# A change to a kernel

A Trainium2 kernel in Tile. Each change is traced through the code before it is run; then its result is given, and at the end why.

## The inputs

From the reference program:

~~~python
D_MODEL = 1024
BATCH = 1
SEQ = 512
DEPTH = 2
DEC_BATCH = 1
DEC_SEQ = 512
PAST_LEN = 128
N_MIXERS = 4
BRANCH = 1024
PLE_DIM = 256
GRID_W = 64
EPS = 1e-6
FN_GROUPS = 8
FN_GDIM = BRANCH // FN_GROUPS
NA_HEADS = 32
NA_HDIM = BRANCH // NA_HEADS
NA_KH_MAX = 8
NA_KW = 16
NA_QCB = 16
NA_KCB = 32
MLA_HEADS = 8
MLA_NOPE = 128
MLA_ROPE = 64
MLA_V = BRANCH // MLA_HEADS
MLA_Q_LORA = 384
MLA_KV_LORA = 256
MLA_QBLOCK = 128
ROPE_THETA = 10000.0
HG_EXPAND = 128
HG_HEADS = BRANCH // HG_EXPAND
HG_DV = BRANCH // HG_HEADS
HG_CHUNK = 64
kernel_name = "hybrid_bidir_fnet_natten_mla_hgrn2"
_drawn_inputs = setup_inputs
def setup_inputs(seed: int = 0) -> dict:
    key = jax.random.key(seed)
    ks = iter(jax.random.split(key, 32))
    nrm = lambda shape, scale: jax.random.normal(next(ks), shape, jnp.float32) * scale
    gain = lambda shape: 1.0 + nrm(shape, 0.02)
    nA, nB, nC, nD = (len(range(m, DEPTH, N_MIXERS)) for m in range(N_MIXERS))
    D = D_MODEL
    return {
        "x_prompt": nrm((BATCH, SEQ, D), 1.0),
        "x_sample": nrm((DEC_BATCH, DEC_SEQ, D), 1.0),
        "p_prompt": nrm((DEPTH, BATCH, SEQ, PLE_DIM), 1.0),
        "p_sample": nrm((DEPTH, DEC_BATCH, DEC_SEQ, PLE_DIM), 1.0),
        "norm_g": gain((DEPTH, D)),
        "fn_w_in": nrm((nA, D, 2 * BRANCH), D ** -0.5),
        "fn_w_mix": nrm((nA, FN_GROUPS, FN_GDIM, FN_GDIM), FN_GDIM ** -0.5),
        "fn_w_out": nrm((nA, BRANCH, D), BRANCH ** -0.5),
        "na_w_in": nrm((nB, D, 4 * BRANCH), D ** -0.5),
        "na_rpb": nrm((nB, NA_HEADS, 2 * NA_KH_MAX - 1, 2 * NA_KW - 1), 0.1),
        "na_w_out": nrm((nB, BRANCH, D), BRANCH ** -0.5),
        "mla_w_in": nrm((nC, D, MLA_Q_LORA + MLA_KV_LORA + MLA_ROPE + BRANCH), D ** -0.5),
        "mla_g_q": gain((nC, MLA_Q_LORA)),
        "mla_w_uq": nrm((nC, MLA_Q_LORA, MLA_HEADS * (MLA_NOPE + MLA_ROPE)), MLA_Q_LORA ** -0.5),
        "mla_g_kv": gain((nC, MLA_KV_LORA)),
        "mla_w_ukv": nrm((nC, MLA_KV_LORA, MLA_HEADS * (MLA_NOPE + MLA_V)), MLA_KV_LORA ** -0.5),
        "mla_w_out": nrm((nC, BRANCH, D), BRANCH ** -0.5),
        "hg_w_in": nrm((nD, D, 5 * BRANCH), D ** -0.5),
        "hg_lb_raw": nrm((DEPTH, 2, BRANCH), 0.1),
        "hg_g_out": gain((nD, BRANCH)),
        "hg_w_out": nrm((nD, BRANCH, D), BRANCH ** -0.5),
        "ple_w": nrm((DEPTH, PLE_DIM, D), PLE_DIM ** -0.5),
        "ple_gate_w": nrm((DEPTH, D, D), D ** -0.5),
        "final_g": gain((D,)),
    }
def setup_inputs(seed=0):
    import zlib
    import numpy as np
    out = dict(_drawn_inputs(seed))
    spreads = {}
    factors = {'norm_g': 5.713, 'na_rpb': 8.0, 'final_g': 2.905}
    for name, (base, spread) in spreads.items():
        noise = np.random.default_rng([zlib.crc32(name.encode()), seed]).standard_normal(out[name].shape)
        drawn = base * np.exp(spread * noise) if base else spread * noise
        out[name] = jnp.asarray(drawn.astype(out[name].dtype))
    for name, factor in factors.items():
        out[name] = (out[name] * factor).astype(out[name].dtype)
    return out
~~~

## The kernel

This version passes the check below. Parts that the changes do not touch are left out, as marked.

~~~python
from contextlib import ExitStack
import numpy as np
import concourse.bass as bass
import concourse.tile as tile
from concourse import mybir
from concourse.masks import make_identity
from concourse._compat import with_exitstack
F32 = mybir.dt.float32
F32R = mybir.dt.float32r
AF = mybir.ActivationFunctionType
ALU = mybir.AluOpType
PSUM = bass.MemoryType.PSUM
DRAM = bass.MemoryType.DRAM
P = 128
KD = 8
TAIL = ((0, 512), (512, 256), (768, 256))
TOK = 512
NSEQ = 2
TT = NSEQ * TOK
NE, NO = 65, 63
NS = 258
EPS = 1e-6
MHB, PEB, SQB, SPS, LP, LV, LN, FOFF, PTB, O4B, STB, WHB, WRB = 1, 7, 3, 1, 4, 7, 8, 7, 3, 4, 3, 4, 3
QSCALE = 32.0 ** -0.5
PASSES = ((0, 0), (0, 1), (1, 0))
@with_exitstack
def kernel_body(ctx: ExitStack, tc: tile.TileContext, xT, pT0, pT1, gains, w_u, w_zk, w_l0, w_ple0,
                      w_mix, dft_c, dft_s, w_na, w_z, bias, w_l1, w_ple1, out):
    nc = tc.nc
    const = ctx.enter_context(tc.tile_pool(name="const", bufs=1))
    wraw = ctx.enter_context(tc.tile_pool(name="wraw", bufs=WRB))
    whl = ctx.enter_context(tc.tile_pool(name="whl", bufs=WHB))
    hap = ctx.enter_context(tc.tile_pool(name="hap", bufs=1))
    psum = ctx.enter_context(tc.tile_pool(name="psum", bufs=1, space=PSUM))
    dram = ctx.enter_context(tc.tile_pool(name="dram", bufs=1, space=DRAM))
    x2_d = [dram.tile([P, TT], F32, name=f"x2_d{k}") for k in range(KD)]
    yz_d = [dram.tile([P, TT], F32, name=f"yz_d{k}") for k in range(KD)]
    sz_d = [dram.tile([P, TT], F32, name=f"sz_d{u}") for u in range(2)]
    sm_d = [dram.tile([NSEQ, 4, TOK], F32, name=f"sm_d{k}") for k in range(KD)]
    rs_d = [dram.tile([NSEQ, 4, TOK], F32, name=f"rs_d{k}") for k in range(KD)]
    pp_d = [[dram.tile([P, TT], F32, name=f"pp_d{l}_{k}") for k in range(KD)] for l in range(2)]
    class Banks:
        def __init__(self, **groups):
            self.groups = {k: list(x) for k, x in groups.items()}
        def tile(self, shape, dt, name, tag, bufs=None):
            ring = self.groups[tag]
            ring.append(ring.pop(0))
            t = psum.tile([P, 512], dt, name=name, tag=f"b{ring[-1]}")
            if len(shape) == 2:
                return t
            return t.rearrange({3: "p (a b) -> p a b", 4: "p (a b c) -> p a b c"}[len(shape)],
                               **dict(zip("abc", shape[1:])))
    def ha(k, dt=F32R):
        return hap.tile([P, 2, TT], dt, name=f"ha{k}", tag=f"ha{k}")
    EW = 2
    YORD = (1, 2, 3, 4, 0, 5, 6, 7)
    KP, TPIN = (0, 1), "pva"
    BM = ((0, KD - 1), (0, KD - 1))
    LOE = "vgvvvgvgvgvgvgvgvgv"
    WFI, WSI = (4, 6, 8, 10, 12, 13), (5, 7, 9, 11, 13, 14)
    PLT = ("pp", "e00", "e01", "o0") * 2 + ("pp", "e00")
    PINS = "p"
    pins = set()
    class Engine:
        def __init__(self, name, eng):
            self.name, self.eng = name, eng
        def __getattr__(self, op):
            def issue(*args, **kw):
                ins = getattr(self.eng, op)(*args, **kw)
                if self.name in pins:
                    tc.keep_in_program_order(ins)
                return ins
            return issue
# ... lines 74 to 76 left out
    gain = const.tile([P, 3, KD], F32, name="gain")
    sp.dma_start(out=gain, in_=gains)
    ident = const.tile([P, P], F32, name="ident")
    make_identity(nc, ident)
    ones = const.tile([P, 2], F32, name="ones")
    g.memset(ones, 1.0)
    eps_t = const.tile([P, 1], F32, name="eps_t")
    g.memset(eps_t, EPS)
    dummy = const.tile([P, 1], F32, name="dummy")
    a.activation(out=dummy, in_=eps_t, func=AF.Sqrt)
    def split2(h, l, src, eng_l):
        a.copy(out=h, in_=src)
        eng_l.tensor_tensor(out=l, in0=src, in1=h.bitcast(F32), op=ALU.subtract)
    def split(hl, src, eng_l):
        split2(hl[:, 0], hl[:, 1], src, eng_l)
    def load_w(src):
        raw = wraw.tile([P, 512], F32, name="raw", tag="raw")
        sp.dma_start(out=raw, in_=src)
        return raw
    def weights(src, last=None):
        hls = []
        for i in range(2):
            raw = load_w(src[:, 512 * i:512 * (i + 1)])
            pool, tag = (last, "hlx") if last else (whl, "hl")
            hl = pool.tile([P, 2, 512], F32R, name="hl", tag=tag, bufs=2 if last else WHB)
            split(hl, raw, g)
            hls.append(hl)
        return hls
    def gemm_steps(ps, hl, rhs, ks=range(KD), first=None, last=None):
        first, last = ks[0] if first is None else first, ks[-1] if last is None else last
        for k in ks:
            for n, (wl, al) in enumerate(PASSES):
                mm(ps, hl[k // 4][:, wl, (k % 4) * P:(k % 4 + 1) * P], rhs(k, al),
                   start=(k == first and n == 0), stop=(k == last and n == 2))
            yield
    def gemm(ps, hl, rhs, ks=range(KD)):
        for _ in gemm_steps(ps, hl, rhs, ks):
            pass
    def stats_sums(srcs, n, pool, ps_pool, tag):
        nt = n // P
        ps = ps_pool.tile([P, 512], F32, name="st_ps", tag=tag)
        for i, src in enumerate(srcs):
            for j in range(nt):
                mm(ps[:, 2 * j:2 * j + 2], src[:, j * P:(j + 1) * P], ones, start=(i == 0 and j == 0),
                   stop=(i == len(srcs) - 1 and j == nt - 1), skip_group_check=True)
        rs = pool.tile([P, 4], F32, name="rs", tag="rs", bufs=2)[:, 0:nt]
        a.activation(out=rs, in_=ps[:, 0:2 * nt:2], func=AF.Sqrt, scale=1.0 / 1024.0, bias=eps_t)
        return rs
    def stats_rows(rs, n, pool):
        v.reciprocal(out=rs, in_=rs)
        return rs
    def stats_bcast(rw, n, ps_pool, tag):
        rb = ps_pool.tile([P, 512], F32, name="rb", tag=tag)
        for j in range(n // P):
            pe_.transpose(rb[:, j * P:(j + 1) * P], rw[:, j:j + 1].broadcast_to([P, P]), ident)
        return rb[:, 0:n]
    def sumsq(acc, k, x, n, pool, eng, hold=False, nb=2):
        if k == 0:
            a.activation(out=acc, in_=x, func=AF.Square)
            return None
        sq = pool.tile([P, TOK], F32, name="sq", tag="sq", bufs=nb)[:, 0:n]
        a.activation(out=sq, in_=x, func=AF.Square)
        if not hold:
            eng.tensor_tensor(out=acc, in0=acc, in1=sq, op=ALU.add)
        return sq
    def ple_units(l, ph, w, pool, psum, nb):
        n = 0
        for s in range(NSEQ):
            for uq in range(2):
                hl = w[uq]
                o = s * TOK
                for ui in range(4):
                    u = 4 * uq + ui
                    pe = pool.tile([P, TOK], F32, name="pe", tag="pe", bufs=nb)
# ... lines 151 to 156 left out
    def ple_gemm(*args):
        for _ in ple_units(*args):
            pass
    xs_ctx = ExitStack()
    xp = xs_ctx.enter_context(tc.tile_pool(name="xp", bufs=1))
    c1 = ExitStack()
    f1t = c1.enter_context(tc.tile_pool(name="f1t", bufs=1))
    ups = Banks(pp=(0,), e00=(1,), e01=(2,), o0=(3,), e10=(4,), e11=(5,), o1=(6,), n=(7,))
    def ups_tile(tag):
        return ups.tile([P, 512], F32, name=f"u_{tag}", tag=tag)
    f0_ctx = ExitStack()
    f0 = f0_ctx.enter_context(tc.tile_pool(name="f0", bufs=1))
    ph = [[f0.tile([P, TT], F32R, name=f"ph{k}{l}") for l in range(2)] for k in range(2)]
    accs = [f0.tile([P, TOK], F32, name=f"acc{s}") for s in range(NSEQ)]
    xk = [xp.tile([P, TT], F32, name=f"x{k}", tag=f"x{k}") for k in range(KD)]
    h0 = [ha(k) for k in range(KD)]
    def ple_psum(n):
        return ups_tile(PLT[n] if n < len(PLT) else "pp")
    pins.update("pv")
    pfs = {}
    def load_p(s):
        for k in range(2):
            pfs[k, s] = f0.tile([P, TOK], F32, name="pf", tag="f", bufs=4)
            sp.dma_start(out=pfs[k, s], in_=pT0[:, k, s * TOK:(s + 1) * TOK])
    def load_x(s):
        for k in range(KD):
            sp.dma_start(out=xk[k][:, s * TOK:(s + 1) * TOK], in_=xT[k, :, s * TOK:(s + 1) * TOK])
    raws = [load_w(w_ple0[0][:, 512 * i:512 * (i + 1)]) for i in range(2)]
    load_p(0)
    for i in range(2):
        raws.append(f0.tile([P, TOK], F32, name="h", tag="h", bufs=4))
# ... lines 188 to 191 left out
    def ple_split(s):
        o = s * TOK
        for k in range(2):
            split2(ph[k][0][:, o:o + TOK], ph[k][1][:, o:o + TOK], pfs[k, s], v)
    plw = [[], []]
    for i, raw in enumerate(raws):
        hl = whl.tile([P, 2, 512], F32R, name="hl", tag="hl")
        split(hl, raw, g)
        plw[i // 2].append(hl)
        if i == 1:
# ... lines 202 to 204 left out
    def ple0(n):
        s, u = n // 8, n % 8
        o, hl = s * TOK, plw[u // 4]
        pp = ples_ps.tile([P, 512], F32, name="u_pp", tag="p")
        ui = u % 4
        gemm(pp, [hl[ui // 2][:, :, (ui % 2) * 256:(ui % 2 + 1) * 256]], lambda k, al: ph[k][al][:, o:o + TOK], ks=range(2))
        return pp
    def ple_out(n, pp, eng):
        s, u = n // 8, n % 8
        pe = f0.tile([P, TOK], F32, name="pe", tag="pe", bufs=PEB)
        if eng is v:
            v.tensor_copy(out=pe, in_=pp)
        else:
            a.copy(out=pe, in_=pp)
        sp.dma_start(out=pp_d[0][u][:, s * TOK:(s + 1) * TOK], in_=pe)
    rbs = []
    def bcast(rw):
        rb = f0.tile([P, TOK], F32, name="rb", tag="rb", bufs=2)
        a.copy(out=rb, in_=stats_bcast(rw, TOK, st_ps, "r"))
        rbs.append(rb)
    hs, fs, wfs, whs = {}, {}, {}, {}
    def h_scale(k, s):
        o = s * TOK
        hs[k, s] = f0.tile([P, TOK], F32, name="h", tag="h", bufs=4)
        v.scalar_tensor_tensor(out=hs[k, s], in0=xk[k][:, o:o + TOK], scalar=gain[:, 0, k:k + 1], in1=rbs[s],
                               op0=ALU.mult, op1=ALU.mult)
    def h_fold(k, s):
        h = hs.pop((k, s))
        f = fs[k, s] = f0.tile([P, TOK], F32, name="f", tag="f", bufs=4)
        v.tensor_tensor(out=f[:, 1:256], in0=h[:, 1:256], in1=h[:, 511:256:-1], op=ALU.add)
        a.copy(out=f[:, 0:512:256], in_=h[:, 0:512:256])
        g.tensor_tensor(out=f[:, 257:512], in0=h[:, 1:256], in1=h[:, 511:256:-1], op=ALU.subtract)
    def h_hi(k, s):
        a.copy(out=h0[k][:, 0, s * TOK:(s + 1) * TOK], in_=fs[k, s])
    def h_lo(k, s, eng):
        o = s * TOK
        eng.tensor_tensor(out=h0[k][:, 1, o:o + TOK], in0=fs.pop((k, s)), in1=h0[k].bitcast(F32)[:, 0, o:o + TOK],
                          op=ALU.subtract)
    def z_split(k, eng):
        hl = whs["z", k] = whl.tile([P, 2, 512], F32R, name="hl", tag="hl")
        split(hl, load_w(w_zk[k]), eng)
    def w_fold(hf, k):
        raw = load_w(w_u[hf, k // 2, :, (k % 2) * 512:(k % 2 + 1) * 512])
        r4 = raw.rearrange("p (g c) -> p g c", g=4)
        wf = wfs[hf, k] = f1t.tile([P, 512], F32, name="wf", tag="wf", bufs=4)
        we = wf[:, 0:4 * NE].rearrange("p (g c) -> p g c", g=4)
        wo = wf[:, 4 * NE:].rearrange("p (g c) -> p g c", g=4)
        v.tensor_tensor(out=we[:, :, 1:64], in0=r4[:, :, 1:64], in1=r4[:, :, 127:64:-1], op=ALU.add)
        a.copy(out=we[:, :, 0:NE:64], in_=r4[:, :, 0:NE:64])
        g.tensor_tensor(out=wo, in0=r4[:, :, 1:64], in1=r4[:, :, 127:64:-1], op=ALU.subtract)
    def w_split(hf, k):
        hl = whs[hf, k] = whl.tile([P, 2, 512], F32R, name="hl", tag="hl")
        split(hl, wfs.pop((hf, k)), v)
# ... lines 258 to 260 left out
    def z_first(k, s, us=range(4)):
        o = s * TOK
        for u in us:
            if k == 0:
                zps[u, s] = zbank.tile([P, 512], F32, name="zf", tag=f"z{u}{s}")
            for n, (wl, al) in enumerate(PASSES):
                mm(zps[u, s], whs["z", k][:, wl, u * P:(u + 1) * P], h0[k][:, al, o:o + TOK],
                   start=(k == 0 and n == 0), stop=(k == KD - 1 and n == 2))
    def z_unfold(z, ps, pool):
        zo = pool.tile([P, 256], F32, name="zo", tag="zo", bufs=1)
        a.activation(out=zo[:, 0:255], in_=ps[:, 257:512], func=AF.Copy, scale=0.5)
        v.tensor_copy(out=z[:, 0:512:256], in_=ps[:, 0:512:256])
        v.scalar_tensor_tensor(out=z[:, 1:256], in0=ps[:, 1:256], scalar=0.5, in1=zo[:, 0:255],
                               op0=ALU.mult, op1=ALU.add)
        v.scalar_tensor_tensor(out=z[:, 511:256:-1], in0=ps[:, 1:256], scalar=0.5, in1=zo[:, 0:255],
                               op0=ALU.mult, op1=ALU.subtract)
        a.activation(out=z, in_=z, func=AF.Silu)
    zrs = []
    def z_out(u, s):
        if s == 0:
            zrs.append(xp.tile([P, TT], F32, name=f"zr{u}", tag=f"x{4 + u}"))
        a.copy(out=zrs[u][:, s * TOK:(s + 1) * TOK], in_=zps.pop((u, s)))
    def z_act(u, s):
        o = s * TOK
        if s == 0:
            zts.append(xp.tile([P, TT], F32, name=f"zt{u}", tag=f"x{u}"))
        z, r = zts[u][:, o:o + TOK], zrs[u][:, o:o + TOK]
        v.tensor_tensor(out=z[:, 1:256], in0=r[:, 1:256], in1=r[:, 257:512], op=ALU.add)
        g.tensor_tensor(out=z[:, 511:256:-1], in0=r[:, 1:256], in1=r[:, 257:512], op=ALU.subtract)
        a.activation(out=z[:, 0:512:256], in_=r[:, 0:512:256], func=AF.Silu)
        for c in (slice(1, 256), slice(257, 512)):
            a.activation(out=z[:, c], in_=z[:, c], func=AF.Silu, scale=0.5)
    def L(f, *x):
        return lambda: f(*x)
    accB = f0.tile([P, TOK], F32, name="accB")
    sqs, rws = {}, {}
    def square(k, s):
        x = xk[k][:, s * TOK:(s + 1) * TOK]
        if k == 1:
            a.activation(out=accB, in_=x, func=AF.Square)
        elif k in (3, 5):
            sumsq(accB, k, x, TOK, f0, g, nb=SQB)
        else:
            sqs[s] = sumsq(accs[s], k, x, TOK, f0, v, hold=(k == 7), nb=SQB)
    def stat(s):
        rws[s] = stats_rows(stats_sums([accs[s], accB, sqs[s]], TOK, f0, st_ps, "s"), TOK, f0)
# ... lines 307 to 359 left out
    def load_tables(cs, sgn):
        sp.dma_start(out=sgn, in_=dft_c[:, P:P + 1])
        for c in range(2):
            ct = f1t.tile([P, 2, NS], F32, name="ct", tag="wf", bufs=4)
            sp.dma_start(out=ct, in_=dft_s[c])
            split(cs[:, c], ct, v)
        dc = f1t.tile([P, P], F32, name="dc", tag="dc")
        sp.dma_start(out=dc, in_=dft_c[:, 0:P])
        return dc
    def load_mix(hf, dc, qp):
        mx = f1t.tile([P, 4, P], F32, name="mx", tag="wf", bufs=4)
        sp.dma_start(out=mx, in_=w_mix[:, 4 * hf:4 * hf + 4])
        q = ups_tile("pp").rearrange("p (a b) -> p a b", a=4)
        mm(q, dc, mx, start=True, stop=True)
        a.copy(out=qp[:, 0, 4 * hf:4 * hf + 4], in_=q)
        v.tensor_tensor(out=qp[:, 1, 4 * hf:4 * hf + 4], in0=q, in1=qp[:, 0, 4 * hf:4 * hf + 4].bitcast(F32),
                        op=ALU.subtract)
    eps_, ops_, nps_ = [], [], []
    def u_bank(hl, k, s, b, n):
        wl, al = PASSES[n]
        st, sp = k == 0 and n == 0, k == KD - 1 and n == 2
        o = s * TOK
        if b < 2:
            mm(eps_[s][b][:, 0:4 * NE], h0[k][:, al, o + b * P:o + (b + 1) * P], hl[:, wl, 0:4 * NE], start=st, stop=sp)
        elif s == NSEQ:
            mm(nps_[0][0:65, 0:4 * NE], h0[k][:, al, 256:769:8], hl[:, wl, 0:4 * NE], start=st, stop=sp)
        else:
            for t in range(2):
                mm(ops_[s][:, t * 4 * NO:(t + 1) * 4 * NO], h0[k][:, al, o + (2 + t) * P:o + (3 + t) * P],
                   hl[:, wl, 4 * NE:], start=(st and t == 0), stop=(sp and t == 1), skip_group_check=True)
    def u_step(hf, k):
        hl = whs.pop((hf, k))
        banks = [(s, b) for s in range(NSEQ) for b in range(3)] + [(NSEQ, 2)]
        if k in BM[hf]:
            order = [(s, b, n) for s, b in banks for n in range(3)]
        else:
            order = [(s, b, n) for n in range(3) for s, b in banks]
        for x in order:
            u_bank(hl, k, *x)
    ych = []
    gps = Banks(z=(0, 1), yp=(2, 3), g=(4, 5, 6, 7), w=(4, 5, 6, 7, 0, 1, 2, 3))
    with c1:
        for hf in range(2):
# ... lines 403 to 417 left out
            if hf == 0:
                f0_ctx.close()
                pins.clear()
                fa = c1.enter_context(tc.tile_pool(name="fa", bufs=1))
                cs = fa.tile([P, 2, 2, 2, NS], F32R, name="cs")
                qp = fa.tile([P, 2, 8, P], F32R, name="qp")
                sgn = fa.tile([P, 1], F32, name="sgn")
                f1 = c1.enter_context(tc.tile_pool(name="f1", bufs=1))
                ee = [f1.tile([P, 2, 2, 8 * NE], F32R, name=f"ee{s}") for s in range(NSEQ)]
                oo = [f1.tile([P, 2, 2, 8, P], F32R, name=f"oo{s}") for s in range(NSEQ)]
# ... lines 428 to 442 left out
            nq = f1t.tile([65, 2, 4, NE], F32R, name="nq", tag="wf", bufs=4)
# ... lines 444 to 450 left out
        f1z = c1.enter_context(tc.tile_pool(name="f1z", bufs=2))
        for gi in range(8):
            y = zts[gi] if gi < 4 else xp.tile([P, TT], F32, name=f"y{gi}", tag=f"x{gi}")
            ych.append(y)
            qm = f1z.tile([P, 2, P], F32R, name="qm", tag="qm", bufs=1)
            g.tensor_scalar(out=qm, in0=qp.bitcast(F32)[:, :, gi], scalar1=sgn, scalar2=None, op0=ALU.mult)
            for s in range(NSEQ):
                z = gps.tile([P, 512], F32, name="z", tag="z")
# ... lines 459 to 466 left out
                zh = f1z.tile([P, 2, NS], F32R, name="zh", tag="zh")
                a.copy(out=zh[:, 0], in_=z[:, 0:NS])
                v.tensor_tensor(out=zh[:, 1], in0=z[:, 0:NS], in1=zh[:, 0].bitcast(F32), op=ALU.subtract)
                yp = gps.tile([P, 512], F32, name="yp", tag="yp")
# ... lines 471 to 475 left out
                if gi < 4:
                    v.tensor_tensor(out=y[:, s * TOK:(s + 1) * TOK], in0=yp, in1=y[:, s * TOK:(s + 1) * TOK], op=ALU.mult)
                else:
                    a.copy(out=y[:, s * TOK:(s + 1) * TOK], in_=yp)
    def gps_tile(name):
        return gps.tile([P, 512], F32, name=name, tag="g", bufs=4)
    x1 = []
    x1h = []
    with tc.tile_pool(name="f2", bufs=1) as f2, tc.tile_pool(name="f2t", bufs=2) as f2t:
        yz = []
        for u in range(8):
            yz.append(f2.tile([P, 2, TT], F32R, name=f"yz{u}"))
        for u in range(4, 8):
            hl = weights(w_l0[u - 4])
            for s in range(NSEQ):
                o = s * TOK
                ps = gps.tile([P, 512], F32, name="zg", tag="w")
                gemm(ps, hl, lambda k, al: h0[k][:, al, o:o + TOK])
                z = f2t.tile([P, TOK], F32, name="zt", tag="zt")
                z_unfold(z, ps, f2t)
                v.tensor_tensor(out=z, in0=z, in1=ych[u][:, o:o + TOK], op=ALU.mult)
                split(yz[u][:, :, o:o + TOK], z, g)
                split(yz[u - 4][:, :, o:o + TOK], ych[u - 4][:, o:o + TOK], g)
        for u in range(8):
            hl = weights(w_l0[4 + u])
            xr = f2t.tile([P, TT], F32, name="xr", tag="xr")
            sp.dma_start(out=xr, in_=xT[u])
            x1k = xp.tile([P, TT], F32, name=f"x1{u}", tag=f"x{u}")
# ... lines 504 to 513 left out
    def gates(pool, l, wg, xh, emit, ready=lambda u: None):
        def load(u):
            hl = weights(wg[u], pool if u == 7 else None)
            pe = pool.tile([P, TT], F32, name="pg", tag="pg", bufs=3)
            sp.dma_start(out=pe, in_=pp_d[l][u])
            return hl, pe
        def block(u, o, n, mid=None, pre=None, root=True):
# ... lines 521 to 525 left out
            sg = pool.tile([P, TOK], F32, name="sg", tag="sg", bufs=2)[:, 0:n]
            a.activation(out=sg, in_=ps, func=AF.Sigmoid)
            if pre:
                pre()
            if u == 7 and root:
                a.activation(out=dummy, in_=ps[:, 0:1], func=AF.Sqrt, scale=0.0, bias=eps_t)
            v.tensor_tensor(out=sg, in0=sg, in1=pe[:, o:o + n], op=ALU.mult)
            emit(u, o, n, sg)
        ws = {0: load(0)}
# ... lines 535 to 546 left out
    with tc.tile_pool(name="f3", bufs=1) as f3:
        accs = [f3.tile([P, TOK], F32, name=f"bcc{s}") for s in range(NSEQ)]
        last = {}
        x2 = [f3.tile([P, TT], F32, name=f"x2{u}") for u in range(8)]
        def emit0(u, o, n, sg):
            dst = x2[u][:, o:o + TOK].rearrange("p (u r c) -> p r u c", u=8, r=8)
            i0 = sg.rearrange("p (r u c) -> p r u c", r=8, u=8)
            i1 = x1[u][:, o:o + TOK].rearrange("p (r u c) -> p r u c", r=8, u=8)
            v.tensor_tensor(out=dst[:, :, 1:8], in0=i0[:, :, 0:7], in1=i1[:, :, 0:7], op=ALU.add)
            last_add[0] = v.tensor_tensor(out=dst[:, :, 0], in0=i0[:, :, 7], in1=i1[:, :, 7], op=ALU.add).ins
            sumsq(accs[o // TOK], u, x2[u][:, o:o + TOK], TOK, f3, g)
            sp.dma_start(out=x2_d[u][:, o:o + TOK], in_=x2[u][:, o:o + TOK])
        h1 = [ha(k) for k in range(KD)]
        def finish0(o, n):
            rw = stats_rows(stats_sums([accs[o // TOK]], n, f3, gps, "z"), n, f3)
            yield
            rb = stats_bcast(rw, n, gps, "yp")
            yield
            for k in range(KD):
                h = f3.tile([P, TOK], F32, name="hb", tag="hb", bufs=5)
                v.scalar_tensor_tensor(out=h, in0=x2[k][:, o:o + TOK], scalar=gain[:, 1, k:k + 1], in1=rb,
                                       op0=ALU.mult, op1=ALU.mult)
                split(h1[k][:, :, o:o + TOK], h, g if k % 2 else v)
        block = gates(f3, 0, w_l0[12:20], x1h, emit0)
# ... lines 571 to 586 left out
        ph = [[xp.tile([P, TT], F32R, name=f"ph1{k}{l}", tag=f"x{2 * k + l}") for l in range(2)] for k in range(2)]
        for s in range(NSEQ):
            o = s * TOK
            for k in range(2):
                raw = load_w(pT1[:, k, o:o + TOK])
                split2(ph[k][0][:, o:o + TOK], ph[k][1][:, o:o + TOK], raw, g)
        ple_gemm(1, ph, [weights(w_ple1[q]) for q in range(2)], f3, lambda n: gps_tile("pp"), 4)
    xs_ctx.close()
    srcp = ctx.enter_context(tc.tile_pool(name="srcp", bufs=1))
    szs = {}
    src_tags = ["qh", "ql", "kh", "kl"]
    pre = {}
    def z_unit(u, sz, ps_pool, func, bufs):
        hl = pre.pop(u, None) or weights(w_z[u])
        szs[u] = sz
        for s in range(NSEQ):
            o = s * TOK
            ps = ps_pool.tile([P, 512], F32, name="zg1", tag="g", bufs=bufs)
            yield from gemm_steps(ps, hl, lambda k, al: h1[k][:, al, o:o + TOK])
            a.activation(out=sz[:, o:o + TOK], in_=ps, func=func)
    def sz_tile(u):
        return srcp.tile([P, TT], F32, name="sz", tag=src_tags[u % 4])
    with ExitStack() as c2:
        at = c2.enter_context(tc.tile_pool(name="at", bufs=1))
        gp = sp_ = tp = op_ = Banks(g=(4, 5, 6), s=(0, 1), t=(7,), o=(2, 3))
        vts = [at.tile([P, 4, 4, 65], F32R, name=f"vt{i}") for i in range(6)]
        qst = [at.tile([98, NSEQ, TOK], F32R, name=f"qst{h}") for h in range(4)]
        kst = [at.tile([98, NSEQ, TOK], F32R, name=f"kst{h}") for h in range(4)]
        for t in kst:
            g.memset(t.bitcast(F32)[96:98], 1.0)
        for t in vts:
            g.memset(t.bitcast(F32)[:, :, :, 64:65], 1.0)
        vt_of, vt_free = {}, list(range(6))
        def vt(c, s):
            return vts[vt_of[c, s]]
        def v_units(sc, s):
            hls = [weights(w_na[6 * sc + i]) for i in range(2)]
            hv = [[h.rearrange("p l (k c) -> p l k c", k=2) for h in x] for x in hls]
            if sc and s:
                vt_free.extend(vt_of[2 * sc - 2, r] for r in range(NSEQ))
            elif sc > 1:
                vt_free.extend(vt_of[2 * sc - 3, r] for r in range(NSEQ))
            for ci in range(2):
                vt_of[2 * sc + ci, s] = vt_free.pop(0)
            pss = [gp.tile([P, 512], F32, name="vg", tag="g") for b in range(2)]
            for kq in range(4):
                for b in range(2):
                    for q in range(2):
                        o = s * TOK + (2 * b + q) * P
                        for k in (2 * kq, 2 * kq + 1):
                            for n, (wl, al) in enumerate(PASSES):
                                mm(pss[b][:, q * 256:(q + 1) * 256], h1[k][:, al, o:o + P],
                                   hv[kq // 2][kq % 2][:, wl, k % 2], start=(q == 0 and k == 0 and n == 0),
                                   stop=(q == 1 and k == KD - 1 and n == 2), skip_group_check=True)
                        yield
            for b, ps in enumerate(pss):
                src = ps.rearrange("p (n i c) -> p i n c", n=8, i=2)
                dst = [vt(2 * sc + ci, s)[:, 2 * b:2 * b + 2].rearrange("p q h c -> p (q h) c") for ci in range(2)]
                for ci in range(2):
                    a.copy(out=dst[ci][:, :, 0:32], in_=src[:, ci])
                for ci in range(2):
                    v.tensor_tensor(out=dst[ci][:, :, 32:64], in0=src[:, ci], in1=dst[ci][:, :, 0:32].bitcast(F32), op=ALU.subtract)
        moves = {}
        done = {(-1, h) for h in range(4)}
        left = [1]
        def stack():
            for c, h, which in list(moves):
                if (c - 1, h) not in done:
                    continue
                if pins and left[0] == 0:
                    return
                left[0] -= 1
                for pt, src in enumerate(moves.pop((c, h, which))):
                    sp.dma_start(out=(qst, kst)[which][h].bitcast(F32)[32 * pt:32 * pt + 32],
                                      in_=src.bitcast(F32)[32 * h:32 * h + 32])
        def qk_units(c):
            for which in range(2):
                hl = weights(w_na[6 * (c // 2) + 2 + 2 * (c % 2) + which])
                nm = "qk"[which]
                for s in range(NSEQ):
                    o = s * TOK
                    ps = gp.tile([P, 512], F32, name="qg", tag="g")
                    yield from gemm_steps(ps, hl, lambda k, al: h1[k][:, al, o:o + TOK])
                    if s == 0:
                        sh, sl = (srcp.tile([P, NSEQ, TOK], F32R, name=nm + r, tag=nm + r) for r in "hl")
                    if which == 0:
                        de = ((slice(0, 448), slice(64, 512)), (slice(448, 512), slice(0, 64)))
                        for d, e in de:
                            a.activation(out=sh[:, s, d], in_=ps[:, e], func=AF.Copy, scale=QSCALE)
                        for d, e in de:
                            v.scalar_tensor_tensor(out=sl[:, s, d], in0=ps[:, e], scalar=QSCALE,
                                                   in1=sh[:, s, d].bitcast(F32), op0=ALU.mult, op1=ALU.subtract)
                    else:
                        a.copy(out=sh[:, s], in_=ps)
                        v.tensor_tensor(out=sl[:, s], in0=ps, in1=sh[:, s].bitcast(F32), op=ALU.subtract)
                for h in range(4):
                    moves[c, h, which] = ((sh, sh, sl), (sh, sl, sh))[which]
                if not pins:
                    stack()
        last_act = [None]
        o4s, sms, mxs, bts, pts, opss = {}, {}, {}, {}, {}, {}
        def scores(c, hh, s, pr):
            if s == 0 and pr == 0:
                bts[c, hh] = [at.tile([P, 6, P], F32, name=f"bt{r}", tag=f"bt{r}", bufs=2) for r in range(2)]
                for r in range(2):
                    nc.scalar.dma_start(out=bts[c, hh][r], in_=bias[4 * c + hh, :, 6 * r:6 * r + 6])
            if pr == 0:
                mxs[c, hh, s] = at.tile([P, 4], F32, name="m", tag="m", bufs=3)
            bt = bts[c, hh][0].rearrange("p (a b) k -> p a (b k)", b=2)
            qs, ks = qst[hh], kst[hh]
            ps = sp_.tile([P, 2, 256], F32, name="sps", tag="s")
            for jj in range(2):
                j = 2 * pr + jj
                if j < 3:
                    kr = ks[0:96, s, j * P:(j + 2) * P]
                else:
                    kr = ks[0:96, s].rearrange("p (t c) -> p t c", t=4)[:, 0:4:3]
                mm(ps[:, jj], qs[0:96, s, j * P:(j + 1) * P], kr, start=True, stop=True)
            yield
            for jj in range(2):
                j = 2 * pr + jj
                v.tensor_tensor_reduce(out=ps[:, jj], in0=ps[:, jj], in1=bt[:, (0, 1, 1, 2)[j]], scale=1.0, scalar=-3.4e38,
                                       op0=ALU.add, op1=ALU.max, accum_out=mxs[c, hh, s][:, j:j + 1])
            yield
        def maxima(c, hh, s):
            ps = sp_.tile([P, 512], F32, name="mps", tag="s")
            pe_.transpose(ps[0:4, 0:P], mxs.pop((c, hh, s)), ident)
            yield
            mh = at.tile([4, 2, P], F32R, name="mh", tag="mh", bufs=MHB)
            a.mul(out=mh[:, 0], in_=ps[0:4, 0:P], mul=-1.0)
            v.scalar_tensor_tensor(out=mh[:, 1], in0=ps[0:4, 0:P], scalar=-1.0, in1=mh[:, 0].bitcast(F32),
                                   op0=ALU.mult, op1=ALU.subtract)
            for l in range(2):
                sp.dma_start(out=qst[hh].bitcast(F32)[96 + l:97 + l, s].rearrange("l (j q) -> l j q", j=4),
                                  in_=mh.bitcast(F32)[:, l])
            yield
        plan = (((1, slice(0, 2)), (3, slice(2, 4))), ((2, slice(2, 0, -1)), (0, slice(0, 4, 3))))
        def probs(c, hh, s, pr):
            qs = qst[hh][:, s].rearrange("p (t c) -> p t c", t=4)
            ks = kst[hh][:, s]
            ps = tp.tile([P, 2, 2, P], F32, name="pps", tag="t")
            for i, (kt, qb) in enumerate(plan[pr]):
                mm(ps[:, i], ks[:, kt * P:(kt + 1) * P], qs[:, qb], start=True, stop=True)
            yield
            bt = bts[c, hh][1]
            bt = bt[:, 0:4].rearrange("p (a b) q -> p a b q", a=2) if pr == 0 else \
                bt.rearrange("p (a b) q -> p a b q", a=2)[:, :, 1:3]
            st = at.tile([P, 2, 2, P], F32, name="st", tag="st", bufs=STB)
            v.tensor_tensor(out=st, in0=ps, in1=bt, op=ALU.add)
            yield
            a.activation(out=st, in_=st, func=AF.Exp)
            hl = [at.tile([P, 2, 2, P], F32R, name=f"pt{r}", tag=f"pt{r}", bufs=PTB) for r in "hl"]
            pts[c, hh, s, pr] = hl
            a.copy(out=hl[0], in_=st)
            g.tensor_tensor(out=hl[1], in0=st, in1=hl[0].bitcast(F32), op=ALU.subtract)
            yield
        def values(c, hh, s, pr):
            if pr == 0:
                opss[c, hh, s] = op_.tile([P, 4, P], F32, name="ops", tag="o")
            ops = opss[c, hh, s]
            hl = pts.pop((c, hh, s, pr))
            for i, (kt, qb) in enumerate(plan[pr]):
                vst = vt(c, s)[:, kt, hh]
                qo, rev = (slice(1, 3), slice(None, None, -1)) if kt == 2 else (qb, slice(0, 2))
                for l in range(2):
                    mm(ops[0:65, qo], vst, hl[l][:, i, rev], start=(pr == 0 and i == 0 and l == 0),
                       stop=(pr == 1 and i == 1 and l == 1), skip_group_check=True)
            yield
            if pr == 0:
                yield
                yield
            del opss[c, hh, s]
            if hh == 0:
                o4s[c, s] = at.tile([P, TOK], F32, name="o4", tag="o4", bufs=O4B)
                sms[c, s] = at.tile([P, TOK], F32, name="sm", tag="sm", bufs=2)
            of = ops.rearrange("p a b -> p (a b)")
            oh = o4s[c, s][32 * hh:32 * hh + 32]
            last_act[0] = a.copy(out=oh, in_=of[32:64]).ins
            a.copy(out=sms[c, s][32 * hh:32 * hh + 1], in_=of[64:65])
            yield
            v.tensor_tensor(out=oh, in0=of[0:32], in1=oh, op=ALU.add)
            yield
        def sums_out(c, s):
            nc.scalar.dma_start(out=sm_d[c][s], in_=sms.pop((c, s))[0:P:32])
        def inverses(c):
            q, qy = (sp, sp) if c < 7 else (nc.scalar, nc.gpsimd)
            sm = at.tile([P, 32], F32, name="si", tag="si", bufs=2)
            nc.scalar.dma_start(out=sm, in_=sm_d[c].rearrange("s h (p t) -> (s h p) t", t=32))
            nc.vector.reciprocal(out=sm, in_=sm)
            q.dma_start(out=rs_d[c].rearrange("s h (p t) -> (s h p) t", t=32), in_=sm)
            rb = at.tile([P, NSEQ, TOK], F32, name="rb", tag="rb")
            for h in range(4):
                q.dma_start(out=rb[32 * h:32 * h + 32], in_=rs_d[c][:, h].unsqueeze(0).broadcast_to([32, NSEQ, TOK]))
            for s in range(NSEQ):
                o4 = o4s.pop((c, s))
                g.tensor_tensor(out=o4, in0=o4, in1=rb[:, s], op=ALU.mult)
                qy.dma_start(out=yz_d[c][:, s * TOK:(s + 1) * TOK], in_=o4)
        def prefetch():
            pre[6] = weights(w_z[6])
        def z_spill(u, then=None):
            hl = weights(w_z[u])
            if then:
                then()
            for s in range(NSEQ):
                o = s * TOK
                ps = gp.tile([P, 512], F32, name="zs", tag="g")
                yield from gemm_steps(ps, hl, lambda k, al: h1[k][:, al, o:o + TOK])
                sz = at.tile([P, 2, 2, P], F32, name="st", tag="st", bufs=STB).rearrange("p a b q -> p (a b q)")
                a.copy(out=sz, in_=ps)
                sp.dma_start(out=sz_d[u // 5][:, o:o + TOK], in_=sz)
        def fill(c):
            if c < 7:
                yield from qk_units(c + 1)
                if c < 6:
                    yield from v_units((c + 2) // 2, c % 2)
            if c == 6:
                yield from z_spill(0)
            if c == 7:
                for u in range(1, 5):
                    yield from z_unit(u, sz_tile(u), gp, AF.Copy, 3)
                yield from z_spill(5, prefetch)
        def chain(*gens):
            for x in gens:
                yield from x
        fills = chain(qk_units(0), v_units(0, 0), v_units(0, 1), *(fill(c) for c in range(8)))
        for _ in range(32 + 16 + 16 - FOFF):
            next(fills)
        pins.update("pv")
        steps = [(c, hh, s, pr) for c in range(8) for hh in range(4) for s in range(NSEQ) for pr in range(2)]
        def at_step(i, pr=None, hh=None):
            if 0 <= i < len(steps) and pr in (None, steps[i][3]) and hh in (None, steps[i][1]):
                return [steps[i]]
            return []
        def run(gens):
            for x in gens:
                next(x)
        ev = []
        for i in range(len(steps) + LN + 4):
            sc = [scores(*x) for x in at_step(i)]
            run(sc)
            run(ev)
            run(sc)
            next(fills, None)
            mx = [maxima(*x[:3]) for x in at_step(i - 1, 1)]
            run(mx)
            pb = [probs(*x) for x in at_step(i - LP)]
            run(pb)
            for x in at_step(i - LP, 1):
                if x[2] == 1:
                    done.add(x[:2])
            left[0] = i % 2
            stack()
            next(fills, None)
            run(mx)
            run(pb)
            run(ev)
            for x in at_step(i - LN, 1, 3):
                sums_out(x[0], x[2])
            for x in at_step(i - LN - 2, 1, 3):
                if x[2] == 1:
                    inverses(x[0])
            ev = [values(*x) for x in at_step(i - LV)]
            run(ev)
            next(fills, None)
            run(pb)
        run(ev)
        run(ev)
        for _ in fills:
            pass
        pins.clear()
    with ExitStack() as c3:
        fin = c3.enter_context(tc.tile_pool(name="fin", bufs=1))
        ft = c3.enter_context(tc.tile_pool(name="fint", bufs=2))
        yz = [None] * KD
        def yz_unit(u, pre):
            sz = szs[u]
            yk = fin.tile([P, 2, TT], F32R, name=f"yzk{u}", tag=f"yz{u}")
            yz[u] = yk
            for s in range(NSEQ):
                o = s * TOK
                if pre:
                    with tc.issue_after(last_act[0]):
                        a.activation(out=sz[:, o:o + TOK], in_=sz[:, o:o + TOK], func=AF.Silu)
                raw = ft.tile([P, TOK], F32, name="raw", tag="yr", bufs=3)
                sp.dma_start(out=raw, in_=yz_d[u][:, o:o + TOK])
                for d, e in ((slice(64, 512), slice(0, 448)), (slice(0, 64), slice(448, 512))):
                    v.tensor_tensor(out=sz[:, o + d.start:o + d.stop], in0=raw[:, e], in1=sz[:, o + d.start:o + d.stop], op=ALU.mult)
                split(yk[:, :, o:o + TOK], sz[:, o:o + TOK], (g, v)[s])
        def z_late(u, sz):
            for _ in z_unit(u, sz, gps, AF.Silu, 4):
                pass
        def sz_load(u):
            szs[u] = ft.tile([P, TT], F32, name=f"sz{u}", tag="pg", bufs=3)
            sp.dma_start(out=szs[u], in_=sz_d[u // 5])
        pins.add("s")
        z_late(6, ft.tile([P, TT], F32, name="sz6", tag="pg", bufs=3))
        pre[7] = weights(w_z[7])
        yz_unit(1, True)
        yz_unit(2, True)
        yz_unit(3, True)
        sz_load(0)
        z_late(7, sz_tile(0))
        pre["o", 0] = weights(w_l1[0])
        yz_unit(4, True)
        sz_load(5)
        yz_unit(0, True)
        yz_unit(5, True)
        pre["o", 1] = weights(w_l1[1])
        yz_unit(6, False)
        yz_unit(7, False)
        x3h = []
        og = {(u, s): gps_tile("og2") for u in range(2) for s in range(NSEQ)}
        for ks in (YORD[:5], YORD[5:]):
            for u in range(2):
                rows = [gemm_steps(og[u, s], pre["o", u], lambda k, al, o=s * TOK: yz[k][:, al, o:o + TOK], ks=ks,
                                   first=YORD[0], last=YORD[-1]) for s in range(NSEQ)]
                for k in ks:
                    for r in rows:
                        next(r)
        for u in range(8):
            hl = pre.pop(("o", u), None) or weights(w_l1[u])
            xr = ft.tile([P, TT], F32, name="xr2", tag="pg", bufs=3)
            sp.dma_start(out=xr, in_=x2_d[u])
            xk_ = ha(u)
            x3h.append(xk_)
            for s in range(NSEQ):
                o = s * TOK
                ps = og.pop((u, s), None)
                if u >= 2:
                    ps = gps_tile("og2")
                    gemm(ps, hl, lambda k, al: yz[k][:, al, o:o + TOK])
                v.tensor_tensor(out=xr[:, o:o + TOK], in0=ps, in1=xr[:, o:o + TOK], op=ALU.add)
                split(xk_[:, :, o:o + TOK], xr[:, o:o + TOK], v if u == 7 else g)
        pins.clear()
        acc = fin.tile([P, TT], F32, name="dcc")
        last = {}
        x4p = [fin.tile([P, 2, TT], F32, name=f"x4{j}", tag=f"yz{j}") for j in range(4)]
        rcs = fin.tile([P, 2, TT], F32, name="rcs", tag="yz4")[:, 0]
        x4 = [x4p[u // 2][:, u % 2] for u in range(8)]
        def recon(u):
            x = x3h[u].bitcast(F32)
            g.tensor_tensor(out=x4[u], in0=x[:, 0], in1=x[:, 1], op=ALU.add)
        def emit1(u, o, n, sg):
            d = x4[u][:, o:o + n]
            v.tensor_tensor(out=d, in0=sg, in1=d, op=ALU.add)
            if u == 7 and o == 768:
                last[o] = ft.tile([P, TOK], F32, name="sq", tag="sq", bufs=2)[:, 0:n]
                v.tensor_tensor(out=last[o], in0=d, in1=d, op=ALU.mult)
            else:
                last[o] = sumsq(acc[:, o:o + n], u, d, n, ft, g, hold=(u == 7))
            if u in KP:
                a.activation(out=d, in_=d, func=AF.Copy, scale=gain[:, 2, u:u + 1])
        rss, rbs1 = {}, {}
        def sums(o, n):
            rss[o] = stats_sums([acc[:, o:o + n], last[o]], n, ft, gps, "z")
        def rows(o, n):
            rss[o] = stats_rows(rss[o], n, ft)
        def bcast1(o, n):
            rb = stats_bcast(rss[o], n, gps, "yp")
            rbs1[o] = rb
        def copy1(o, n):
            rc = rcs[:, o:o + n]
            a.copy(out=rc, in_=rbs1[o])
            for k in KP:
                y = x4[k][:, o:o + n]
                g.tensor_tensor(out=y, in0=y, in1=rc, op=ALU.mult)
                store(o, n, k)
        def store(o, n, k):
            left1[o, k // 2] = left1.get((o, k // 2), 0) + 1
            if left1[o, k // 2] == 2:
                j = k // 2
                sp.dma_start(out=out[2 * j:2 * j + 2, :, o:o + n].rearrange("k p n -> p k n"), in_=x4p[j][:, :, o:o + n])
        left1 = {}
        def scale(o, n, ks):
            for k in ks:
                y = x4[k][:, o:o + n]
                v.scalar_tensor_tensor(out=y, in0=y, scalar=gain[:, 2, k:k + 1], in1=rbs1[o], op0=ALU.mult, op1=ALU.mult)
                store(o, n, k)
        KD1 = [k for k in (2, 3, 4, 5, 6, 7) if k not in KP]
        pins.add("g")
        block = gates(ft, 1, w_l1[8:16], x3h, emit1, recon)
        pins.update(TPIN)
        A, B, C = TAIL
        for u in (5, 6, 7):
            block(u, *A, root=False)
        block(5, *B)
        sums(*A)
        rows(*A)
        block(6, *B)
        bcast1(*A)
        copy1(*A)
        block(7, *B, root=False)
        scale(*A, KD1[0:2])
        block(5, *C)
        sums(*B)
        scale(*A, KD1[2:4])
        rows(*B)
        block(6, *C)
        scale(*A, KD1[4:])
        block(7, *C, mid=lambda: bcast1(*B), pre=lambda: copy1(*B))
        sums(*C)
        scale(*B, KD1[0:3])
        rows(*C)
        scale(*B, KD1[3:4])
        bcast1(*C)
        scale(*B, KD1[4:])
        copy1(*C)
        scale(*C, KD1)
        pins.clear()
def _units(w):
    k, n = w.shape[0] // P, w.shape[1] // P
    return w.reshape(k, P, n, P).transpose(2, 1, 0, 3).reshape(n, P, k * P)
def _ple(w):
    return _units(w).reshape(2, 4, P, 256).transpose(0, 2, 1, 3).reshape(2, P, 1024)
def _perm():
    t = np.arange(TOK)
    r, c = t // 64, t % 64
    pos = ((c // 8 + 1) % 8) * 64 + r * 8 + c % 8
    inv = np.empty(TOK, np.int64)
    inv[pos] = t
    return inv
def _tables():
    t = np.arange(256)[:, None]
    s = np.arange(NS)[None, :]
    ang = 2.0 * np.pi * ((t * s) % TOK) / TOK
    cos, sin = np.cos(ang), np.sin(ang)
    sin[:, 256] = 0.0
    sin[0] = 1.0 - 2.0 * (np.arange(NS) % 2)
    dft_s = np.stack([x.reshape(2, P, NS).transpose(1, 0, 2) for x in (cos, sin)]).astype(np.float32)
    c = np.arange(P)[:, None]
    ce, co = np.arange(NE)[None, :], np.arange(1, 64)[None, :]
    te = np.cos(2.0 * np.pi * ((c * ce) % P) / P) / 256.0
    to = -np.sin(2.0 * np.pi * ((c * co) % P) / P) / 256.0
    sg = np.where(np.arange(P) < NE, 1.0, -1.0)[:, None]
    dft_c = np.concatenate([te, to, sg], axis=1).astype(np.float32)
    return dft_s, dft_c
def _bias(rpb):
    ktc = ((56, 0), (8, 16), (24, 32), (40, 48))
    half = np.arange(2)[:, None, None]
    r = np.arange(8)[None, :, None]
    c8 = np.arange(8)[None, None, :]
    out = np.full((rpb.shape[0], P, 3, 256), -3.0e38, rpb.dtype)
    for ty, (j, kts) in enumerate(((0, (0, 1)), (1, (1, 2)), (3, (0, 3)))):
        qc = (16 * j + 8 * half + 0 * r + c8).reshape(P, 1)
        qr = (0 * half + r + 0 * c8).reshape(P, 1)
        kc = np.concatenate([(np.array(ktc[k])[:, None, None] + 0 * r + c8).reshape(P) for k in kts])[None, :]
        kr = np.concatenate([(0 * half + r + 0 * c8).reshape(P)] * 2)[None, :]
        win = np.clip(qc - 8, 0, 48)
        ok = (kc >= win) & (kc < win + 16)
        pq, pk = np.nonzero(ok)
        dr = (kr - qr + 7)[pq, pk]
        dc = (kc - qc + 15)[pq, pk]
        out[:, pq, ty, pk] = rpb[:, dr, dc]
    return out
def _layout(i):
    c = np.ascontiguousarray
    inv = _perm()
    xT = np.concatenate([i["x_prompt"][0].T, i["x_sample"][0].T], axis=1).reshape(KD, P, TT)
    pp, ps = i["p_prompt"], i["p_sample"]
    pT0 = np.concatenate([pp[0, 0].T, ps[0, 0].T], axis=1).reshape(2, P, TT).transpose(1, 0, 2)
    pT1 = np.concatenate([pp[1, 0][inv].T, ps[1, 0][inv].T], axis=1).reshape(2, P, TT).transpose(1, 0, 2)
    gains = np.concatenate([i["norm_g"], i["final_g"][None]], axis=0).reshape(3, KD, P).transpose(2, 0, 1)
    w_in = i["fn_w_in"][0]
    w_u = w_in[:, :1024].reshape(4, 2, P, 2, 512).transpose(3, 0, 2, 1, 4).reshape(2, 4, P, 1024)
    w_zk = w_in[:, 1024:1536].reshape(KD, P, 512)
    w_l0 = np.concatenate([_units(w_in[:, 1536:]), _units(i["fn_w_out"][0]), _units(i["ple_gate_w"][0])], axis=0)
    w_mix = i["fn_w_mix"][0].transpose(1, 0, 2)
    wn = i["na_w_in"][0]
    us = []
    qkvz = [wn[:, n * 1024:(n + 1) * 1024] for n in range(4)]
    qu, ku, zu = _units(qkvz[0]), _units(qkvz[1]), _units(qkvz[3])
    vw = qkvz[2].reshape(8 * P, 4, 2, 2, 2, 32).transpose(0, 1, 3, 4, 2, 5)
    vu = vw.reshape(2, 4, P, 4, 256).transpose(3, 0, 2, 1, 4).reshape(4, 2, P, 1024)
    for sc in range(4):
        us += [vu[sc, 0], vu[sc, 1]]
        for k in (2 * sc, 2 * sc + 1):
            us += [qu[k], ku[k]]
    w_l1 = np.concatenate([_units(i["na_w_out"][0]), _units(i["ple_gate_w"][1])], axis=0)
    dft_s, dft_c = _tables()
    bias = _bias(i["na_rpb"][0])
    b6 = bias.reshape(-1, P, 6, P)
    bias_t = np.stack([b6[:, :, n] for n in (1, 2, 3, 5, 0, 4)], axis=2).transpose(0, 3, 2, 1)
    return {
        "xT": c(xT), "pT0": c(pT0), "pT1": c(pT1), "gains": c(gains), "w_u": c(w_u), "w_zk": c(w_zk), "w_l0": c(w_l0),
        "w_ple0": c(_ple(i["ple_w"][0])), "w_mix": c(w_mix), "dft_c": dft_c, "dft_s": dft_s,
        "w_na": c(np.stack(us)), "w_z": c(zu), "bias": c(np.concatenate([b6, bias_t], axis=2)), "w_l1": c(w_l1), "w_ple1": c(_ple(i["ple_w"][1])),
    }
def kernel(**inputs):
# ... lines 1075 to 1078 left out
    for name, arr in _layout({k: np.asarray(x) for k, x in inputs.items()}).items():
        arrays[f"in_{name}_dram"] = arr
        args.append(nc.dram_tensor(f"in_{name}_dram", arr.shape, mybir.dt.from_np(arr.dtype), kind="ExternalInput").ap())
    args.append(nc.dram_tensor("out_0_dram", (KD, P, TT), F32, kind="ExternalOutput").ap())
# ... lines 1083 to 1094 left out
~~~

## The check

Each version is built for the chip and then run in the instruction-level simulator with its race detector on. The run must end, and the outputs must be finite and agree with the reference within bounds. A version can fail by a data race, a semaphore race, a deadlock, NaN or inf, wrong values, a read of memory that it has not written, or a refusal by the build. The simulator fills memory that was never written with NaN and refuses most reads of bytes that still belong to an earlier tile. Tile gives a tile its slot at its first write; tiles of one tag take their slots in the order in which the code first writes them, while other ready work may be reordered; a deadlock over slots is found when the kernel is built. The race detector takes semaphore waits and drains, with what follows from them, as order. Queue order serves between TensorE's matmuls and transposes, except in the row-tile case below; on another engine it does not order a compute instruction's write after an earlier compute instruction's read, whatever the distance. It also counts as data races, when nothing orders them, two engines on one PSUM bank and 32-partition quadrant, reads included; two matmuls from different row tiles of one tiling mode into one bank and quadrant; and two Pool instructions in which different Q7 cores both read or both write the same 16 partitions, the cores being counted from each operand's start partition. A wait on an engine's compute instruction covers its earlier compute instructions. Most reads of SBUF or PSUM bytes last written under another tensor's name are refused, padding included.

## Change 1, to the kernel above

~~~diff
--- before.py
+++ after.py
@@ -780,7 +780,8 @@
             for s in range(NSEQ):
                 o4 = o4s.pop((c, s))
                 g.tensor_tensor(out=o4, in0=o4, in1=rb[:, s], op=ALU.mult)
-                qy.dma_start(out=yz_d[c][:, s * TOK:(s + 1) * TOK], in_=o4)
+                for d, e in ((slice(64, 512), slice(0, 448)), (slice(0, 64), slice(448, 512))):
+                    qy.dma_start(out=yz_d[c][:, s * TOK + d.start:s * TOK + d.stop], in_=o4[:, e])
         def prefetch():
             pre[6] = weights(w_z[6])
         def z_spill(u, then=None):
@@ -869,8 +870,7 @@
                         a.activation(out=sz[:, o:o + TOK], in_=sz[:, o:o + TOK], func=AF.Silu)
                 raw = ft.tile([P, TOK], F32, name="raw", tag="yr", bufs=3)
                 sp.dma_start(out=raw, in_=yz_d[u][:, o:o + TOK])
-                for d, e in ((slice(64, 512), slice(0, 448)), (slice(0, 64), slice(448, 512))):
-                    v.tensor_tensor(out=sz[:, o + d.start:o + d.stop], in0=raw[:, e], in1=sz[:, o + d.start:o + d.stop], op=ALU.mult)
+                v.tensor_tensor(out=sz[:, o:o + TOK], in0=raw, in1=sz[:, o:o + TOK], op=ALU.mult)
                 split(yk[:, :, o:o + TOK], sz[:, o:o + TOK], (g, v)[s])
         def z_late(u, sz):
             for _ in z_unit(u, sz, gps, AF.Silu, 4):
@@ -881,6 +881,7 @@
         pins.add("s")
         z_late(6, ft.tile([P, TT], F32, name="sz6", tag="pg", bufs=3))
         pre[7] = weights(w_z[7])
+        pre["o", 1] = weights(w_l1[1], ft)
         yz_unit(1, True)
         yz_unit(2, True)
         yz_unit(3, True)
@@ -891,7 +892,6 @@
         sz_load(5)
         yz_unit(0, True)
         yz_unit(5, True)
-        pre["o", 1] = weights(w_l1[1])
         yz_unit(6, False)
         yz_unit(7, False)
         x3h = []
~~~

### Trace

1. Hunks in order.
 - `inverses`: one store of `o4` into `yz_d[c]` becomes two, with columns rotated by 64; touches DRAM `yz_d`, SBUF tag `o4`, queues `sp` (c<7) and `nc.gpsimd` (c=7).
 - `yz_unit`: two multiplies with rotated slices of `raw` become one over 512 columns; tag `yr` and the tiles `sz`.
 - After `pre[7]`: `pre["o", 1] = weights(w_l1[1], ft)`, taking tag `hlx` in `ft`, two `raw` slots of `wraw`.
 - The old `pre["o", 1] = weights(w_l1[1])` in `whl` is removed.

2. Is the rotation the same one? Before, `yz_d[t]=o4[t]` and the multiply paired `sz[64:512]` with `raw[0:448]`, and `sz[0:64]` with `raw[448:512]`. Now the stores put `o4[:, 0:448]` at columns `s*512+64 .. s*512+512`, and `o4[:, 448:512]` at `s*512 .. s*512+64`. For s=1 these are 576..1024 and 512..576. Then `raw[64]` equals `o4[0]`, and `raw[0]` equals `o4[448]`. The unrotated multiply gives the same products for both s.

3. Are all bytes of `yz_d` written before they are read? Per s the two ranges are 448+64=512 columns, disjoint, on 128 partitions. The load `in_=yz_d[u][:, o:o + TOK]` overlaps both stores, so Tile makes it wait for both. For c=7 the stores sit on the gpsimd queue and the load on `sp`; the dependence comes from the tile's access history, not from the queue. The only printed readers of `yz_d` are these loads, so no other reader keeps the old order.

4. Can `o4` be overwritten while the second store still reads it? `O4B`=4 and each c takes two slots. The release depends on all accessors, both stores included; the write of `o4` at c+2 waits for them. The shapes [128,448] and [128,64] match on both sides, with a contiguous last dim. The 64-column run is 256 bytes, below the 512 bytes the Trainium skill gives for line rate; that costs time, and the store ranges stay disjoint.

5. New multiply: `in0=raw` [128,512] and `in1=sz[:, o:o+TOK]`, output exactly over `in1`. Both inputs are SBUF starting at partition 0, so the two-inputs-in-different-quadrants hazard of the Trainium skill's VectorE page does not arise. Output and input coincide elementwise, so no shifted overlap exists. `sz` is written by Silu, `z_late` or `sz_load` beforehand, as each call shows.

6. Does `hlx` in `ft` need new space? A tile is 2*512*4=4096 bytes, two slots 8192. `gates(ft, 1, ...)` already calls `weights(wg[u], pool if u == 7 else None)` with `pool`=`ft`, thus the same tag, shape and `bufs=2`. The tag existed, so its size does not grow.

7. Do the two users of `hlx` collide? `pre["o", 1]` is first written ahead; its last readers are the `og` gemms for u=1, over both `ks` halves ending at `YORD[-1]`=7. The second user is the gate's u=7 load, written later in code and waiting on those gemms. Those gemms need `yz` tiles, not gate weights. No cycle.

8. `whl` ring, four slots: `pre[6]` holds pair A, `pre[7]` pair B. `pre["o", 0]` takes A after `z_late(6)`. u=2's weights now take B after `z_late(7)`, and u=3's take A after the `og` gemms for u=0. Every slot waits on earlier work.

9. `wraw` has three slots, and `pins.add("s")` plausibly pins the `sp` queue (the lines naming engines are left out). Sequence: z7a, z7b, o1a, o1b, then yz loads, then o0a. o1b waits for the z7a split, whose `hl` takes the slots of unit 5, finished in the fills loop. o0a waits for z7b's slot, and o0b for that of o1a, whose split writes `hlx`.

10. Could the earlier `hlx` write block on memory of the closed `at` pool in a circle? The last `at` users are `inverses(7)`, with queues `nc.scalar` and `nc.gpsimd`, and the unit-5 spill stores, all earlier in code. None needs a later `sp` load. `sz6` in `ft` crosses the same pool boundary. So the wait ends.

11. Same name for readers: `gemm_steps(og[u, s], pre["o", u], ...)` and `pre.pop(("o", u), None)` still find the key; index `hl[k // 4]` meets two tiles. The removed block carried no explicit wait.

12. Weighing: the riskiest new access is the early `hlx` write, closed by the existing `ft` tag for gate unit 7 and by its readers preceding that unit. The rotation is moved, not lost. No fault was found, so a pass is forecast.

Verdict before the run: it passes the check (chance of passing: 91 in 100).

### Result

The version passed the check.

## Why change 1 passed

A near version was refused by the build:

~~~text
ValueError: Not enough space for pool "fint" with 34.0625 kb per partition, max_allocated=0 in MemoryType.SB. There was 29.15625 kb per partition left
  Pool allocated at kernel.py:860
  line 1084, in kernel: kernel_body(tc, *args)
~~~

From that version to this one:

~~~diff
--- before.py
+++ after.py
@@ -882,5 +882,5 @@
         z_late(6, ft.tile([P, TT], F32, name="sz6", tag="pg", bufs=3))
         pre[7] = weights(w_z[7])
-        pre["o", 1] = weights(w_l1[1], fin)
+        pre["o", 1] = weights(w_l1[1], ft)
         yz_unit(1, True)
         yz_unit(2, True)
~~~

The easiest place to break was SBUF space for the early weights. In `weights(w_l1[1], ft)` the argument makes `pool, tag = (last, "hlx")` with `bufs=2`, each tile [P, 2, 512] of 4-byte values, so 4 KiB twice. `ft` already holds that tag, because `gates(ft, 1, ...)` calls `weights(wg[u], pool if u == 7 else None)`. Same tag shares slots, so `ft` does not grow.

Its size adds up to the message: `yr` 6, `pg` 12, `hlx` 8, `sg` 4 and `sq` 4 KiB, plus `rs` at 0.0625, is 34.0625 KiB. So `hlx` is counted in `ft` even in the near version.

There, `fin` as the argument gives `fin` a second `hlx` of 8 KiB. Only 29.15625 KiB were left for "fint", 4.90625 short. Without that copy 37.15625 KiB remain, 3.09375 spare. The message states the space rule; the tag rule and sizes come from the code.

Reuse is ordered: the gate's unit 7 tiles are written after the `og` gemms that read `pre["o", 1]`, and those gemms need no gate weights.

The rotation only moved: stores of `o4[:, e]` at `d` put the same value opposite each `sz` column, and both cover all 512 columns.

The trace in hindsight. The forecast was right. Step 6 decided it: `hlx` already stood in `ft`, and the near version's 34.0625 KiB confirms that. Recounted: 4096 and 8192 bytes, 448+64=512 columns, 256-byte runs, three `raw` slots and four `hl` slots all hold. Step 9 rested on a guess that `pins.add("s")` pins the `sp` queue, since the lines naming engines are left out; the gate's order in step 7 rests partly on the left-out part of `gates`. The result settles the doubts in steps 7, 9 and 10 about slot cycles at build, and those in steps 3 and 4 about races on `yz_d` and `o4` in the simulator. The chip was not run.

To carry over. When a weight load moves into another pool, check whether that pool already has the tag with the same shape and `bufs`. If it lacks the tag, add the full slots to that pool and recount it and the pools allocated after it.
